# A change to a kernel

A Trainium2 kernel in Tile for eight cores. Each change is traced through the code before it is run; then its result is given, and at the end why.

## The inputs

From the reference program:

~~~python
D_MODEL = 1024
BATCH = 1
SEQ = 4096
DEPTH = 1
CTX_LEN = 256
GRID_W = 64
D_HGRN = 512
HGRN_HEADS = 4
HGRN_HEAD_DIM = D_HGRN // HGRN_HEADS
HGRN_CHUNK = 64
D_CONV = 512
CONV_WIDTH = 31
D_MIX = D_HGRN + D_CONV
SPLITS = [D_HGRN, 2 * D_HGRN, 3 * D_HGRN, 4 * D_HGRN, 5 * D_HGRN,
          5 * D_HGRN + D_CONV, 5 * D_HGRN + 2 * D_CONV]
D_IN = 5 * D_HGRN + 3 * D_CONV
EPS = 1e-6
kernel_name = "hymba_hgrn2_conformer_dit_block"
_first_inputs = setup_float32
_narrow_inputs = setup_float32
_drawn_inputs = setup_float32
def setup_float32(seed: int = 0) -> dict:
    key = jax.random.key(0)
    ks = jax.random.split(key, 20)
    nrm = jax.random.normal
    f32 = jnp.float32
    return {
        "x": nrm(ks[0], (BATCH, SEQ, D_MODEL), f32),
        "c": nrm(ks[1], (BATCH, D_MODEL), f32),
        "ctx": nrm(ks[2], (BATCH, CTX_LEN, D_MODEL), f32),
        "c_ctx": nrm(ks[3], (D_MODEL,), f32),
        "norm_g": 1.0 + 0.02 * nrm(ks[4], (DEPTH, D_MODEL), f32),
        "w_mod": 0.5 * D_MODEL ** -0.5 * nrm(ks[5], (DEPTH, D_MODEL, 3 * D_MODEL), f32),
        "b_mod": 0.02 * nrm(ks[6], (DEPTH, 3 * D_MODEL), f32),
        "w_in": D_MODEL ** -0.5 * nrm(ks[7], (DEPTH, D_MODEL, D_IN), f32),
        "lb_logits": 0.5 * nrm(ks[8], (DEPTH + 1, 2, D_HGRN), f32),
        "hgrn_norm_g": 1.0 + 0.02 * nrm(ks[9], (DEPTH, D_HGRN), f32),
        "conv_w": CONV_WIDTH ** -0.5 * nrm(ks[10], (DEPTH, CONV_WIDTH, D_CONV), f32),
        "conv_b": 0.02 * nrm(ks[11], (DEPTH, D_CONV), f32),
        "conv_ln_g": 1.0 + 0.02 * nrm(ks[12], (DEPTH, D_CONV), f32),
        "conv_ln_b": 0.02 * nrm(ks[13], (DEPTH, D_CONV), f32),
        "w_out": D_MIX ** -0.5 * nrm(ks[14], (DEPTH, D_MIX, D_MODEL), f32),
        "final_norm_g": 1.0 + 0.02 * nrm(ks[15], (D_MODEL,), f32),
    }
def setup_float32(seed=0):
    import zlib
    import numpy as np
    out = dict(_first_inputs(seed))
    spreads = {}
    factors = {'ctx': 8.0,
     'c_ctx': 8.0,
     'norm_g': 8.0,
     'b_mod': 3.95,
     'hgrn_norm_g': 28.505,
     'conv_b': 24.531,
     'conv_ln_g': 40.192,
     'conv_ln_b': 39.072,
     'final_norm_g': 8.283}
    for name, (base, spread) in spreads.items():
        noise = np.random.default_rng([zlib.crc32(name.encode()), seed]).standard_normal(out[name].shape)
        drawn = base * np.exp(spread * noise) if base else spread * noise
        out[name] = __import__('jax').numpy.asarray(drawn.astype(out[name].dtype))
    for name, factor in factors.items():
        out[name] = (out[name] * factor).astype(out[name].dtype)
    return out
def setup_float32(seed=0):
    out = dict(_narrow_inputs(seed))
    wider = {'hgrn_norm_g': 4.59, 'conv_ln_g': 4.67, 'conv_ln_b': 4.64, 'final_norm_g': 3.25}
    for name, times in wider.items():
        mean = out[name].mean()
        out[name] = (mean + times * (out[name] - mean)).astype(out[name].dtype)
    return out
def setup_float32(seed=0):
    import zlib
    import numpy as np
    out = dict(_drawn_inputs(seed))
    spreads = {}
    factors = {}
    for name, (base, spread) in spreads.items():
        noise = np.random.default_rng([zlib.crc32(name.encode()), seed]).standard_normal(out[name].shape)
        drawn = base * np.exp(spread * noise) if base else spread * noise
        out[name] = __import__('jax').numpy.asarray(drawn.astype(out[name].dtype))
    for name, factor in factors.items():
        out[name] = (out[name] * factor).astype(out[name].dtype)
    return out
def setup_inputs():
    return {k: jnp.asarray(v).astype(jnp.bfloat16) for k, v in setup_float32(0).items()}
~~~

## The kernel

This version passes the check below. Parts that the changes do not touch are left out, as marked.

~~~python
# ... lines 1 to 7 stand in the diff
)
AF = mybir.ActivationFunctionType
ALU = mybir.AluOpType
BF = mybir.dt.bfloat16
# ... lines 12 to 17 stand in the diff
    ax = ("core_a", "core_b", "hbm")
    return {
        "x": (None, ax, None),
        "w_mod": (None, None, ax),
        "b_mod": (None, ax),
    }
def kernel(tc, ins, outs):
    nc = tc.nc
    out = outs[0]
    x = ins["x"][0]
    ctx = ins["ctx"][0]
    w_in = ins["w_in"][0]
    w_out = ins["w_out"][0]
    w_mod = ins["w_mod"][0]
    V, S, G, T = nc.vector, nc.scalar, nc.gpsimd, nc.tensor
    def bcast(ap, n):
        return ap.unsqueeze(len(ap.shape)).broadcast_to([*ap.shape, n])
    bf = ml_dtypes.bfloat16
    ident_d = nc.inline_tensor(np.eye(128, dtype=np.float32).astype(bf), name="ident_c")
# ... lines 37 to 46 left out
    oh_d = nc.inline_tensor(oh, name="onehot_c")
    pid = nc.partition_id()
# ... lines 49 to 88 stand in the diff
        n = 8 if j < 3 else 7
        nc.scalar.dma_start(
            wtap[8 * j : 8 * j + n, :],
            ins["conv_w"][0, j : j + 4 * (n - 1) + 1 : 4, :],
        )
    dmask = sb.tile([128, 32], BF, name="dmask")
    nc.scalar.dma_start(dmask[:], dmask_d[:, :])
    mask = sb.tile([128, 2, 512], U8, name="mask")
    nc.scalar.dma_start(mask[:], mask_d[:, :, :])
    flags = sb.tile([128, 16], F32, name="flags")
    nc.sync.dma_start(flags[:], oh_d[bass.ds(pid, 1), :].broadcast_to([128, 16]))
    wcz = sb.tile([128, 8, 128], BF, name="wcz")
    nc.sync.dma_start(wcz[:], w_in[:, bass.ds(pid * 128 + 512, 128)].rearrange("(k p) n -> p k n", p=128))
    wcv = sb.tile([128, 8, 128], BF, name="wcv")
    nc.sync.dma_start(wcv[:], w_in[:, bass.ds((pid % 4) * 128 + 1536, 128)].rearrange("(k p) n -> p k n", p=128))
    fgrow = sb.tile([128, 1024], BF, name="fgrow")
    nc.scalar.dma_start(fgrow[:], ins["final_norm_g"].rearrange("(o d) -> o d", o=1).broadcast_to([128, 1024]))
    zer = sb.tile([1, 512], BF, name="zer")
    V.memset(zer[:], 0.0)
    epst = sb.tile([128, 1], F32, name="epst")
    V.memset(epst[:], EPS)
    ones128 = sb.tile([128, 128], BF, name="ones128")
# ... lines 111 to 151 stand in the diff
        for kk in range(2):
            k = 2 * kp + kk
            for i in range(4):
# ... lines 155 to 163 stand in the diff
        for kk in range(4):
            k = 4 * kp + kk
            for i in range(2):
                T.transpose(pt[:, kk, 128 * i : 128 * (i + 1)], cn[:, i, 128 * k : 128 * (k + 1)], ident[:])
# ... lines 168 to 255 stand in the diff
    V.tensor_tensor_scan(cP[:], onesf[:], cg[:], 0.0, ALU.mult, ALU.add)
    e1 = sb.tile([128, 256], F32, name="e1")
    V.tensor_scalar(e1[:], cP[:], cP[:, 255:256], -1.0, ALU.subtract, ALU.mult)
    e2 = sb.tile([128, 256], F32, name="e2")
    V.tensor_tensor(e2[:], cP[:], cg[:], ALU.subtract)
    V.tensor_scalar(e1[:], e1[:], flags[:, 8:9], None, ALU.mult)
    V.scalar_tensor_tensor(e1[:], e2[:], flags[:, 9:10], e1[:], ALU.mult, ALU.add)
    S.activation(e1[:], e1[:], AF.Exp)
    ckh = sb.tile([128, 256], BF, name="ckh")
    V.tensor_tensor(ckh[:], ck[:], e1[:], ALU.mult)
    pct = pmm((128, 2, 128), BF)
    for i in range(2):
        T.transpose(pct[:, i, :], ckh[:, 128 * i : 128 * (i + 1)], ident[:])
    ckT = sb.tile([128, 2, 128], BF, name="ckT")
    V.tensor_copy(ckT[:], pct[:])
# ... lines 271 to 282 stand in the diff
        return ap.rearrange("p (g e b) -> p g e b", e=2, b=B)
    for d in range(2):
        rev = d == 1
        def mi(i, n=8):
            return n - 1 - i if rev else i
# ... lines 288 to 298 stand in the diff
            p = 8 + s
            V.tensor_tensor(g4[:, :, mi(p, 16)], g4[:, :, mi(p - 1, 16)], g4[:, :, mi(p, 16)], ALU.add)
            p = 7 - s
            V.tensor_tensor(g4[:, :, mi(p, 16)], g4[:, :, mi(p + 1, 16)], g4[:, :, mi(p, 16)], ALU.subtract)
        A = sb.tile([128, 128], F32, name="A", tag="A")
        V.tensor_scalar(A[:], g4[:, :, mi(0, 16)], -1.0, None, ALU.mult)
        R = g4[:, :, mi(15, 16)]
        C = sb.tile([128, 128], F32, name="C", tag="C")
        V.tensor_tensor(C[:], A[:], R, ALU.add)
# ... lines 308 to 310 left out
        for i in range(8):
            V.tensor_tensor(P[:, :, i + 1], P[:, :, i], C3[:, :, mi(i)], ALU.add)
# ... lines 313 to 322 left out
        V.tensor_tensor(AP, A3, Ps, ALU.add)
        V.tensor_tensor(RP0[:], R3, Pe, ALU.subtract)
        V.tensor_tensor(RP, RP0[:], bcast(P[:, :, 8], 8), ALU.add)
        V.tensor_copy(tb[:, 640:656], P[:, :, 8])
        V.memset(tb[:, 0:64], 0.0)
        V.tensor_tensor(tb[:, 320:384].rearrange("p (n g) -> p n g", g=4), R3[:, :, first::2], A3[:, :, second::2], ALU.add)
        for pr in range(2):
# ... lines 330 to 333 left out
            V.tensor_tensor(tb[:, 64:128].rearrange("p (n g i) -> p n g i", g=2, i=2)[:, :, pr, :], AP[:, :, sm : sm + 2], bcast(mid, 2), ALU.subtract)
# ... lines 335 to 342 left out
        etot = sb.tile([128, 4, 5], F32, name="etot", tag="etot")
        etb = tb
        S.activation(etb[:], tb[:], AF.Exp)
        S.activation(etot[:], tot[:], AF.Exp)
        V.tensor_copy(ssend[:, 4 * d : 4 * d + 4, 128:129], etot[:, :, 4:5])
        qt = sb.tile([128, 2048], BF, name="qt", tag="qt")
        kt = sb.tile([128, 2048], BF, name="kt", tag="kt")
        for dst, sc in ((qt, 1.0), (kt, -1.0)):
            dv = dst[:].rearrange("p (b t) -> p b t", t=16)
            V.memset(dv[:, :, mi(7, 16)], 1.0)
            if not rev:
                S.activation(dv[:, :, 8:16], g4[:, :, 8:16], AF.Exp, scale=sc)
                S.activation(dv[:, :, 0:7], g4[:, :, 1:8], AF.Exp, scale=sc)
            else:
                S.activation(dv[:, :, 0:8], g4[:, :, 0:8], AF.Exp, scale=sc)
                S.activation(dv[:, :, 9:16], g4[:, :, 8:15], AF.Exp, scale=sc)
        qf = q[:].rearrange("p h t -> p (h t)")
        kf = kk[:].rearrange("p h t -> p (h t)")
        V.tensor_tensor(qt[:], qt[:], qf, ALU.mult)
        V.tensor_tensor(kt[:], kt[:], kf, ALU.mult)
        lv = {}
        k16 = sb.tile([128, 2048], BF, name="k16", tag="k16")
        V.tensor_tensor(bview(k16[:], 16)[:, :, first, :], bview(kt[:], 16)[:, :, first, :], bcast(etb[:, 320:384], 16), ALU.mult)
        G.tensor_copy(bview(k16[:], 16)[:, :, second, :], bview(kt[:], 16)[:, :, second, :])
        for B, off, m in ((32, 64, 2), (64, 128, 4)):
            for nm, src, half, o2 in (("q", qt, second, off), ("k", kt, first, off + 320)):
                dst = sb.tile([128, 1024], BF, name=f"l{nm}{B}", tag=f"l{nm}{B}")
                sv = bview(src[:], B)[:, :, half, :]
                V.tensor_tensor(
                    dst[:].rearrange("p (g i t) -> p g i t", i=m, t=16),
                    sv.rearrange("p g (i t) -> p g i t", t=16),
                    bcast(etb[:, o2 : o2 + 64].rearrange("p (g i) -> p g i", i=m), 16),
                    ALU.mult,
                )
                lv[nm, B] = dst
        q128 = sb.tile([128, 2048], BF, name="q128", tag=f"q128{d}")
        k128 = sb.tile([128, 2048], BF, name="k128", tag="k128")
        V.tensor_tensor(k128[:].rearrange("p (b t) -> p b t", t=16), kt[:].rearrange("p (b t) -> p b t", t=16), bcast(etb[:, 512:640], 16), ALU.mult)
        V.tensor_tensor(q128[:].rearrange("p (b t) -> p b t", t=16), qt[:].rearrange("p (b t) -> p b t", t=16), bcast(etb[:, 192:320], 16), ALU.mult)
        q128s.append(q128)
        khT = sb.tile([128, 4, 512], BF, name="khT", tag="khT")
        for n in range(4):
            pt = pmm((128, 512), BF)
            for h in range(4):
                T.transpose(pt[:, 128 * h : 128 * (h + 1)], k128[:, 512 * h + 128 * n : 512 * h + 128 * (n + 1)], ident[:])
            S.copy(khT[:, n, :], pt[:])
        eD = etb[:, 640:656]
        for st in range(4):
            n = mi(st, 4)
            pd = pmm()
            for h in range(4):
                T.matmul(pd[:, 128 * h : 128 * (h + 1)], lhsT=khT[:, n, 128 * h : 128 * (h + 1)], rhs=vt[:, n, 128 * h : 128 * (h + 1)], start=True, stop=True)
            for h in range(4):
                hs = slice(128 * h, 128 * (h + 1))
                dst = ssend[:, 4 * d + h, 0:128] if st == 3 else sloc[:, d, st + 1, hs]
                if st == 0:
                    S.copy(dst, pd[:, hs])
                else:
                    V.scalar_tensor_tensor(dst, sloc[:, d, st, hs], eD[:, 4 * h + n : 4 * h + n + 1], pd[:, hs], ALU.mult, ALU.add)
        for h in range(4):
# ... lines 403 to 425 stand in the diff
    tile_mesh_alltoall_device(tc, srecv[:], ssend[:], replica_groups=GROUPS)
    sdec = sb.tile([128, 8], F32, name="sdec")
    V.tensor_copy(sdec[:], srecv[:, :, 128])
    vpid = V.partition_id()
    bw = vpid // 4
    def ridx(r):
# ... lines 432 to 438 stand in the diff
        if r < 7:
            V.scalar_tensor_tensor(
                st_f[r + 1][:].unsqueeze(1),
                st_f[r][:].unsqueeze(1),
                sdec[:, bass.ds(ri, 1)],
                srecv[:, bass.ds(ri, 1), 0:128],
                ALU.mult,
                ALU.add,
# ... lines 447 to 458 stand in the diff
    for j in range(4):
        nc.scalar.dma_start(wsel[32 * j : 32 * j + 32, :, :], wT[:].rearrange("p (b r) -> p b r", r=32)[:, :, 8 * j : 8 * j + 8])
    wblk = sb.tile([128, 128, 32], BF, name="wblk", tag="w8")
    G.tensor_tensor(
        wblk[:],
        dmask[:].unsqueeze(1).broadcast_to([128, 128, 32]),
        bcast(wsel[:].rearrange("p b m -> p (b m)"), 32),
        ALU.mult,
    )
    for t in range(2):
        V.tensor_copy(
            cpad[:, t, 120 : 120 + 512].rearrange("p (r f) -> p r f", r=8),
            crecv[:, :, 64 * t : 64 * t + 64],
        )
    y = sb.tile([128, 4, 512], BF, name="y", tag="c4")
    ysend = sb.tile([128, 8, 128], BF, name="ysend")
    yrecv = sb.tile([128, 8, 128], BF, name="yrecv")
    for half, src in ((1, cpad), (0, upad)):
        X = sb.tile([128, 4, 2, 768], BF, name="X", tag="X")
        sv = src[:] if half == 1 else src[:].rearrange("p t y c -> p t (y c)")
        for g in range(4):
            for j in range(4):
                sh = 8 * j if half == 1 else j
                L = 764 if half == 0 else 736
                nc.sync.dma_start(X[32 * j : 32 * j + 32, g, :, 0:L], sv[32 * g : 32 * g + 32, :, sh : sh + L])
        for t in range(2):
            p = pmm()
            for m in range(8):
                for g in range(4):
                    b = (2 * half + t) * 4 + g
                    if half == 1:
                        rhs = X[:, g, t, 32 * m : 32 * m + 512]
                    else:
                        rhs = X[:, g, t, :].rearrange("p (y c) -> p y c", y=8)[:, :, 4 * m : 4 * m + 64]
                    T.matmul(p[32 * g : 32 * g + 32, :], lhsT=wblk[:, 8 * b + m, :], rhs=rhs, start=(m == 0), stop=(m == 7), skip_group_check=True)
            tt = 2 * half + t
            cb = col[:, 52 + tt : 53 + tt]
            if half == 1:
                V.tensor_scalar(ysend[:, :, 64 * t : 64 * t + 64], p[:].rearrange("p (r f) -> p r f", r=8), cb, None, ALU.add)
            else:
                V.tensor_scalar(y[:, tt, :], p[:], cb, None, ALU.add)
    tile_mesh_alltoall_device(tc, yrecv[:], ysend[:], replica_groups=GROUPS)
    for t in range(2):
        V.tensor_copy(
            y[:, 2 + t, :].rearrange("p (y r c) -> p y r c", y=8, r=8),
            yrecv[:, :, 64 * t : 64 * t + 64].rearrange("p r (y c) -> p y r c", y=8),
        )
    br = sb.tile([128, 8, 512], BF, name="br", tag="sig0")
    pmean = pmm()
    for t in range(4):
        T.matmul(pmean[:], lhsT=ones512[:], rhs=y[:, t, :], start=(t == 0), stop=(t == 3))
    sq = sb.tile([128, 4, 512], BF, name="sq", tag="cT")
    for t in range(4):
        V.tensor_tensor(y[:, t, :], y[:, t, :], pmean[:], ALU.subtract)
        S.activation(sq[:, t, :], y[:, t, :], AF.Square)
    pvar = pmm()
    for t in range(4):
        T.matmul(pvar[:], lhsT=ones512[:], rhs=sq[:, t, :], start=(t == 0), stop=(t == 3))
    rln = sb.tile([128, 512], BF, name="rln")
# ... lines 518 to 601 stand in the diff
~~~

## The check

Each version is built for the chip and then run in the instruction-level simulator with its race detector on. The run must end, and the outputs must be finite and agree with the reference within bounds. A version can fail by a data race, a semaphore race, a deadlock, NaN or inf, wrong values, a read of memory that it has not written, or a refusal by the build. The simulator fills memory that was never written with NaN and refuses most reads of bytes that still belong to an earlier tile. Tile gives a tile its slot at its first write; tiles of one tag take their slots in the order in which the code first writes them, while other ready work may be reordered; a deadlock over slots is found when the kernel is built. The race detector takes semaphore waits and drains, with what follows from them, as order. Queue order serves between TensorE's matmuls and transposes, except in the row-tile case below; on another engine it does not order a compute instruction's write after an earlier compute instruction's read, whatever the distance. It also counts as data races, when nothing orders them, two engines on one PSUM bank and 32-partition quadrant, reads included; two matmuls from different row tiles of one tiling mode into one bank and quadrant; and two Pool instructions in which different Q7 cores both read or both write the same 16 partitions, the cores being counted from each operand's start partition. A wait on an engine's compute instruction covers its earlier compute instructions. Most reads of SBUF or PSUM bytes last written under another tensor's name are refused, padding included.

## Change 1, to the kernel above

~~~diff
--- before.py
+++ after.py
@@ -1,7 +1,7 @@
 import numpy as np
 import ml_dtypes
 import concourse.bass as bass
-from concourse import mybir
+from concourse import libnrt, mybir
 from concourse.kernels.custom_comms.mesh import (
     tile_mesh_allgather_device,
     tile_mesh_alltoall_device,
@@ -12,6 +12,7 @@
 F32 = mybir.dt.float32
 U8 = mybir.dt.uint8
 GROUPS = [list(range(8))]
+I32 = mybir.dt.int32
 EPS = 1e-6
 LB_FLOOR = 1.2e-4
 def input_shard_spec():
@@ -49,40 +50,39 @@
     from contextlib import ExitStack
     es = ExitStack()
     sb = es.enter_context(tc.sbuf_pool(name="sb", bufs=1))
-    ps = es.enter_context(tc.psum_pool(name="ps", bufs=4))
-    pso = es.enter_context(tc.psum_pool(name="pso", bufs=4))
+    ps = es.enter_context(tc.psum_pool(name="ps", bufs=8))
     def pmm(shape=(128, 512), dt=F32):
         return ps.tile(list(shape), dt, name="mm", tag="mm")
-    def po(shape=(128, 512), dt=F32):
-        return pso.tile(list(shape), dt, name="po", tag="po")
-    vec = sb.tile([64, 128], BF, name="vec")
-    V.memset(vec[:], 0.0)
+    po = pmm
+    vec = sb.tile([32, 128], BF, name="vec")
+    vec2 = sb.tile([32, 128], BF, name="vec2")
     ident = sb.tile([128, 128], BF, name="ident")
-    nc.sync.dma_start(ident[:], ident_d[:, :])
-    nc.scalar.dma_start(vec[0:8, :], ins["c"][0].rearrange("(k p) -> k p", p=128))
+    G.memset(vec[:], 0.0)
+    nc.sync.dma_start(vec[0:8, :], ins["c"][0].rearrange("(k p) -> k p", p=128))
     nc.scalar.dma_start(vec[8:16, :], ins["c_ctx"].rearrange("(k p) -> k p", p=128))
+    wmod = sb.tile([128, 8, 384], BF, name="wmod", tag="w8")
+    nc.sync.dma_start(wmod[:], w_mod.rearrange("(k p) n -> p k n", p=128))
+    nc.scalar.dma_start(ident[:], ident_d[:, :])
     nc.scalar.dma_start(vec[16:19, :], ins["b_mod"][0].rearrange("(k p) -> k p", p=128))
     nc.scalar.dma_start(vec[24:32, :], ins["norm_g"][0].rearrange("(k p) -> k p", p=128))
-    nc.scalar.dma_start(vec[32:48, :], ins["lb_logits"].rearrange("l d (h p) -> (l d h) p", p=128))
-    nc.scalar.dma_start(vec[48:52, :], ins["hgrn_norm_g"][0].rearrange("(k p) -> k p", p=128))
-    nc.scalar.dma_start(vec[52:56, :], ins["conv_b"][0].rearrange("(k p) -> k p", p=128))
-    nc.scalar.dma_start(vec[56:60, :], ins["conv_ln_g"][0].rearrange("(k p) -> k p", p=128))
-    nc.scalar.dma_start(vec[60:64, :], ins["conv_ln_b"][0].rearrange("(k p) -> k p", p=128))
-    wmod = sb.tile([128, 8, 384], BF, name="wmod", tag="w8")
-    nc.sync.dma_start(wmod[:], w_mod.rearrange("(k p) n -> p k n", p=128))
     xt = sb.tile([128, 4, 1024], BF, name="xt", tag="xt")
     for i in range(4):
         nc.sync.dma_start(xt[:, i, :], x[128 * i : 128 * (i + 1), :])
-    ctxt = sb.tile([128, 2, 1024], BF, name="ctxt", tag="c4")
-    nc.sync.dma_start(ctxt[:], ctx.rearrange("(n p) d -> p n d", p=128))
     wg = {}
     def load_w(c):
         t = sb.tile([128, 8, 512], BF, name="wg", tag="wg", bufs=3)
         nc.sync.dma_start(t[:], w_in[:, 512 * c : 512 * (c + 1)].rearrange("(k p) n -> p k n", p=128))
         wg[c] = t
-    ORDER = [5, 6, 1, 2, 3, 0, 4, 7]
-    for c in ORDER[:3]:
-        load_w(c)
+    load_w(1)
+    nc.scalar.dma_start(vec2[0:16, :], ins["lb_logits"].rearrange("l d (h p) -> (l d h) p", p=128))
+    ctxt = sb.tile([128, 2, 1024], BF, name="ctxt", tag="c4")
+    nc.sync.dma_start(ctxt[:], ctx.rearrange("(n p) d -> p n d", p=128))
+    load_w(2)
+    load_w(0)
+    nc.scalar.dma_start(vec2[16:20, :], ins["hgrn_norm_g"][0].rearrange("(k p) -> k p", p=128))
+    nc.scalar.dma_start(vec2[20:24, :], ins["conv_b"][0].rearrange("(k p) -> k p", p=128))
+    nc.scalar.dma_start(vec2[24:28, :], ins["conv_ln_g"][0].rearrange("(k p) -> k p", p=128))
+    nc.scalar.dma_start(vec2[28:32, :], ins["conv_ln_b"][0].rearrange("(k p) -> k p", p=128))
     wtap = sb.tile([32, 512], BF, name="wtap")
     G.memset(wtap[:], 0.0)
     for j in range(4):
@@ -111,41 +111,53 @@
     V.memset(ones128[:], 1.0 / 128)
     ones512 = sb.tile([128, 128], BF, name="ones512")
     V.memset(ones512[:], 1.0 / 512)
-    pv = po((128, 64), BF)
-    T.transpose(pv[:], vec[:], ident[0:64, 0:64])
     col = sb.tile([128, 64], F32, name="col")
-    V.tensor_copy(col[:], pv[:])
+    pv = po((128, 32), BF)
+    T.transpose(pv[:], vec[:], ident[0:32, 0:32])
+    V.tensor_copy(col[:, 0:32], pv[:])
+    cth = sb.tile([128, 16], F32, name="cth")
+    S.activation(cth[:], pv[:, 0:16], AF.Tanh, scale=0.5)
     csil = sb.tile([128, 8, 2], BF, name="csil")
-    csig = sb.tile([128, 16], F32, name="csig")
-    S.activation(csig[:], col[:, 0:16], AF.Sigmoid)
-    V.tensor_tensor(csil[:], col[:, 0:16].rearrange("p (s k) -> p k s", s=2), csig[:].rearrange("p (s k) -> p k s", s=2), ALU.mult)
+    V.scalar_tensor_tensor(csil[:], cth[:].rearrange("p (s k) -> p k s", s=2), 1.0, col[:, 0:16].rearrange("p (s k) -> p k s", s=2), ALU.add, ALU.mult)
     pm = po((128, 3, 2))
     for j in range(3):
         for k in range(8):
             T.matmul(pm[:, j, :], lhsT=wmod[:, k, 128 * j : 128 * (j + 1)], rhs=csil[:, k, :], start=(k == 0), stop=(k == 7))
     mymod = sb.tile([128, 8], F32, name="mymod")
-    V.memset(mymod[:], 0.0)
-    V.tensor_tensor(mymod[:, 0:6].rearrange("p (j s) -> p j s", s=2), pm[:], bcast(col[:, 16:19], 2), ALU.add)
+    G.memset(mymod[:], 0.0)
+    V.scalar_tensor_tensor(mymod[:, 0:6].rearrange("p (j s) -> p j s", s=2), pm[:], 0.5, bcast(col[:, 16:19], 2), ALU.mult, ALU.add)
     allmod = sb.tile([128, 8, 8], F32, name="allmod")
     tile_mesh_allgather_device(tc, allmod[:], mymod[:], "R p f -> S p R f", replica_groups=GROUPS)
+    def rsqrt(ms, n):
+        it = sb.tile([128, n], I32, name="rs_i", tag="rs_i", bufs=2)
+        t = sb.tile([128, n], F32, name="rs_t", tag="rs_t", bufs=2)
+        V.tensor_scalar(it[:], ms.bitcast(I32), 1, None, ALU.arith_shift_right)
+        V.tensor_scalar(it[:], it[:], -1, 0x5F3759DF, ALU.mult, ALU.add)
+        y = it[:].bitcast(F32)
+        for _ in range(3):
+            V.tensor_tensor(t[:], y, y, ALU.mult)
+            V.scalar_tensor_tensor(t[:], t[:], -0.5, ms, ALU.mult, ALU.mult)
+            V.scalar_tensor_tensor(y, t[:], 1.5, y, ALU.add, ALU.mult)
+        return y
     mod = sb.tile([128, 24, 2], F32, name="mod")
     V.tensor_copy(mod[:].rearrange("p (r j) s -> p r (j s)", r=8), allmod[:, :, 0:6])
     scl = sb.tile([128, 8, 2], F32, name="scl")
     V.scalar_tensor_tensor(scl[:], mod[:, 8:16, :], 1.0, bcast(col[:, 24:32], 2), ALU.add, ALU.mult)
-    def norm_tile(src, dst):
-        junk = sb.tile([128, 1024], BF, name="junk", tag="scr", bufs=4)
-        ss = sb.tile([128, 1], F32, name="ss", tag="ss", bufs=4)
-        S.activation(junk[:], src, AF.Square, accum_out=ss[:])
-        r1 = sb.tile([128, 1], F32, name="r1", tag="r1", bufs=4)
-        S.activation(r1[:], ss[:], AF.Ln, scale=1.0 / 1024, bias=epst[:])
-        r2 = sb.tile([128, 1], F32, name="r2", tag="r2", bufs=4)
-        S.activation(r2[:], r1[:], AF.Exp, scale=-0.5)
-        V.tensor_scalar(dst, src, r2[:], None, ALU.mult)
+    def norm_tiles(srcs, dsts):
+        n = len(srcs)
+        ss = sb.tile([128, n], F32, name="ss", tag="ss", bufs=4)
+        for i, src in enumerate(srcs):
+            junk = sb.tile([128, 1024], BF, name="junk", tag="scr", bufs=4)
+            S.activation(junk[:], src, AF.Square, accum_out=ss[:, i : i + 1])
+        V.tensor_scalar(ss[:], ss[:], 1.0 / 1024, EPS, ALU.mult, ALU.add)
+        r = rsqrt(ss[:], n)
+        for i, (src, dst) in enumerate(zip(srcs, dsts)):
+            V.tensor_scalar(dst, src, r[:, i : i + 1], None, ALU.mult)
     xcn = sb.tile([128, 6, 1024], BF, name="xcn", tag="X")
     xn = xcn[:, 0:4, :]
     cn = xcn[:, 4:6, :]
-    for i in range(4):
-        norm_tile(xt[:, i, :], xn[:, i, :])
+    for i in (0, 2):
+        norm_tiles([xt[:, i, :], xt[:, i + 1, :]], [xn[:, i, :], xn[:, i + 1, :]])
     aT = sb.tile([128, 8, 512], BF, name="aT", tag="aT")
     for kp in range(4):
         pt = po((128, 2, 512), BF)
@@ -155,9 +167,69 @@
                 T.transpose(pt[:, kk, 128 * i : 128 * (i + 1)], xn[:, i, 128 * k : 128 * (k + 1)], ident[:])
         for kk in range(2):
             k = 2 * kp + kk
-            V.tensor_scalar(aT[:, k, :], pt[:, kk, :], scl[:, k, 0:1], mod[:, k, 0:1], ALU.mult, ALU.add)
-    for i in range(2):
-        norm_tile(ctxt[:, i, :], cn[:, i, :])
+            if kk:
+                S.activation(aT[:, k, :], pt[:, kk, :], AF.Identity, scale=scl[:, k, 0:1], bias=mod[:, k, 0:1])
+            else:
+                V.tensor_scalar(aT[:, k, :], pt[:, kk, :], scl[:, k, 0:1], mod[:, k, 0:1], ALU.mult, ALU.add)
+    def proj_ch(c, h):
+        p = pmm()
+        for k in range(8):
+            T.matmul(p[:], lhsT=wg[c][:, k, 128 * h : 128 * (h + 1)], rhs=aT[:, k, :], start=(k == 0), stop=(k == 7))
+        return p
+    def proj_tok(c, n):
+        p = pmm()
+        for k in range(8):
+            T.matmul(p[:], lhsT=aT[:, k, 128 * n : 128 * (n + 1)], rhs=wg[c][:, k, :], start=(k == 0), stop=(k == 7))
+        return p
+    pv2 = po((128, 32), BF)
+    T.transpose(pv2[:], vec2[:], ident[0:32, 0:32])
+    V.tensor_copy(col[:, 32:64], pv2[:])
+    lbd = sb.tile([128, 8], F32, name="lbd")
+    V.tensor_tensor(lbd[:], col[:, 32:40], col[:, 40:48], ALU.subtract)
+    lb = sb.tile([128, 8], F32, name="lb")
+    S.activation(lb[:], lbd[:], AF.Tanh, scale=0.5)
+    V.tensor_scalar(lb[:], lb[:], 0.5, 0.5, ALU.mult, ALU.add)
+    V.tensor_scalar(lb[:], lb[:], LB_FLOOR, None, ALU.max)
+    c1 = sb.tile([128, 8], F32, name="c1")
+    V.tensor_scalar(c1[:], lb[:], 0.5, 0.5, ALU.mult, ALU.add)
+    c2 = sb.tile([128, 8], F32, name="c2")
+    V.tensor_scalar(c2[:], lb[:], -0.5, 0.5, ALU.mult, ALU.add)
+    nc2 = sb.tile([128, 8], F32, name="nc2")
+    V.tensor_scalar(nc2[:], lb[:], 0.5, -0.5, ALU.mult, ALU.add)
+    hg2 = sb.tile([128, 4], F32, name="hg2")
+    V.tensor_scalar(hg2[:], col[:, 48:52], 0.5, None, ALU.mult)
+    tmp8 = sb.tile([128, 8], F32, name="tmp8")
+    lbm = sb.tile([128, 1], F32, name="lbm")
+    V.tensor_tensor(tmp8[:], lb[:], flags[:, 0:8], ALU.mult)
+    V.reduce_sum(lbm[:], tmp8[:], axis=mybir.AxisListType.X)
+    c1m = sb.tile([128, 1], F32, name="c1m")
+    V.tensor_scalar(c1m[:], lbm[:], 0.5, 0.5, ALU.mult, ALU.add)
+    c2m = sb.tile([128, 1], F32, name="c2m")
+    V.tensor_scalar(c2m[:], lbm[:], -0.5, 0.5, ALU.mult, ALU.add)
+    nc2m = sb.tile([128, 1], F32, name="nc2m")
+    V.tensor_scalar(nc2m[:], lbm[:], 0.5, -0.5, ALU.mult, ALU.add)
+    sig = [sb.tile([128, 4, 512], F32, name=f"sig{d}", tag=f"sig{d}") for d in range(2)]
+    kks = [sb.tile([128, 4, 512], BF, name=f"kk{d}", tag=f"kk{d}") for d in range(2)]
+    for d in range(2):
+        for h in range(4):
+            p = proj_ch(1 + d, h)
+            S.activation(sig[d][:, h, :], p[:], AF.Tanh, scale=0.5)
+        for h in range(4):
+            hd = 4 * d + h
+            V.tensor_scalar(kks[d][:, h, :], sig[d][:, h, :], nc2[:, hd : hd + 1], c2[:, hd : hd + 1], ALU.mult, ALU.add)
+            S.activation(sig[d][:, h, :], sig[d][:, h, :], AF.Ln, bias=c1[:, hd : hd + 1], scale=c2[:, hd : hd + 1])
+        load_w(3 if d == 0 else 5)
+    q = sb.tile([128, 4, 512], BF, name="q", tag="q")
+    for h in range(4):
+        p = proj_ch(0, h)
+        S.copy(q[:, h, :], p[:])
+    load_w(6)
+    vt = sb.tile([128, 4, 512], BF, name="vt")
+    for n in range(4):
+        p = proj_tok(3, n)
+        S.copy(vt[:, n, :], p[:])
+    load_w(4)
+    norm_tiles([ctxt[:, 0, :], ctxt[:, 1, :]], [cn[:, 0, :], cn[:, 1, :]])
     cT = sb.tile([128, 8, 256], BF, name="cT", tag="cT")
     for kp in range(2):
         pt = po((128, 4, 256), BF)
@@ -168,88 +240,21 @@
         for kk in range(4):
             k = 4 * kp + kk
             V.tensor_scalar(cT[:, k, :], pt[:, kk, :], scl[:, k, 1:2], mod[:, k, 1:2], ALU.mult, ALU.add)
-    lbd = sb.tile([128, 8], F32, name="lbd")
-    V.tensor_tensor(lbd[:], col[:, 32:40], col[:, 40:48], ALU.subtract)
-    lb0 = sb.tile([128, 8], F32, name="lb0")
-    S.activation(lb0[:], lbd[:], AF.Sigmoid)
-    lb = sb.tile([128, 8], F32, name="lb")
-    V.tensor_scalar(lb[:], lb0[:], LB_FLOOR, None, ALU.max)
-    olb = sb.tile([128, 8], F32, name="olb")
-    V.tensor_scalar(olb[:], lb[:], -1.0, 1.0, ALU.mult, ALU.add)
-    nolb = sb.tile([128, 8], F32, name="nolb")
-    V.tensor_scalar(nolb[:], lb[:], -1.0, None, ALU.add)
-    tmp8 = sb.tile([128, 8], F32, name="tmp8")
-    lbm = sb.tile([128, 1], F32, name="lbm")
-    V.tensor_tensor(tmp8[:], lb[:], flags[:, 0:8], ALU.mult)
-    V.reduce_sum(lbm[:], tmp8[:], axis=mybir.AxisListType.X)
-    olbm = sb.tile([128, 1], F32, name="olbm")
-    V.tensor_scalar(olbm[:], lbm[:], -1.0, 1.0, ALU.mult, ALU.add)
-    nolbm = sb.tile([128, 1], F32, name="nolbm")
-    V.tensor_scalar(nolbm[:], lbm[:], -1.0, None, ALU.add)
-    def proj_ch(c, h):
-        p = pmm()
-        for k in range(8):
-            T.matmul(p[:], lhsT=wg[c][:, k, 128 * h : 128 * (h + 1)], rhs=aT[:, k, :], start=(k == 0), stop=(k == 7))
-        return p
-    upad = sb.tile([128, 2, 8, 96], BF, name="upad")
-    G.memset(upad[:], 0.0)
-    cpad = sb.tile([128, 2, 768], BF, name="cpad")
-    G.memset(cpad[:], 0.0)
-    csend = sb.tile([128, 8, 128], BF, name="csend")
-    crecv = sb.tile([128, 8, 128], BF, name="crecv")
-    ubf = sb.tile([128, 4, 512], BF, name="ubf", tag="k16")
-    for h in (2, 3, 0, 1):
-        p = proj_ch(5, h)
-        S.copy(ubf[:, h, :], p[:])
-    for h in (2, 3, 0, 1):
-        p = proj_ch(6, h)
-        sg = sb.tile([128, 512], BF, name="sg", tag="sg", bufs=2)
-        S.activation(sg[:], p[:], AF.Sigmoid)
-        if h >= 2:
-            dst = csend[:, :, 64 * (h - 2) : 64 * (h - 1)].rearrange("p r (y c) -> p y r c", y=8)
-            a = ubf[:, h, :].rearrange("p (y r c) -> p y r c", y=8, r=8)
-            b = sg[:].rearrange("p (y r c) -> p y r c", y=8, r=8)
-        else:
-            dst = upad[:, h, :, 15:79]
-            a = ubf[:, h, :].rearrange("p (y c) -> p y c", y=8)
-            b = sg[:].rearrange("p (y c) -> p y c", y=8)
-        V.tensor_tensor(dst, a, b, ALU.mult)
-    tile_mesh_alltoall_device(tc, crecv[:], csend[:], replica_groups=GROUPS)
-    load_w(2)
-    load_w(3)
-    sig = [sb.tile([128, 4, 512], F32, name=f"sig{d}", tag=f"sig{d}") for d in range(2)]
-    for d in range(2):
-        for h in range(4):
-            p = proj_ch(1 + d, h)
-            S.activation(sig[d][:, h, :], p[:], AF.Sigmoid)
-    load_w(0)
-    load_w(4)
-    load_w(7)
     pz = pmm((128, 256))
     for k in range(8):
         T.matmul(pz[:], lhsT=wcz[:, k, :], rhs=cT[:, k, :], start=(k == 0), stop=(k == 7))
     csg = sb.tile([128, 256], F32, name="csg", tag="lq32")
-    S.activation(csg[:], pz[:], AF.Sigmoid)
+    S.activation(csg[:], pz[:], AF.Tanh, scale=0.5)
     pcv = pmm((128, 2, 128))
     for i in range(2):
         for k in range(8):
             T.matmul(pcv[:, i, :], lhsT=cT[:, k, 128 * i : 128 * (i + 1)], rhs=wcv[:, k, :], start=(k == 0), stop=(k == 7))
     cv = sb.tile([128, 2, 128], BF, name="cv")
     S.copy(cv[:], pcv[:])
-    vt = sb.tile([128, 4, 512], BF, name="vt")
-    for n in range(4):
-        p = pmm()
-        for k in range(8):
-            T.matmul(p[:], lhsT=aT[:, k, 128 * n : 128 * (n + 1)], rhs=wg[3][:, k, :], start=(k == 0), stop=(k == 7))
-        S.copy(vt[:, n, :], p[:])
-    q = sb.tile([128, 4, 512], BF, name="q", tag="q")
-    for h in range(4):
-        p = proj_ch(0, h)
-        S.copy(q[:, h, :], p[:])
     cg = sb.tile([128, 256], F32, name="cg", tag="lk32")
-    S.activation(cg[:], csg[:], AF.Ln, bias=lbm[:], scale=olbm[:])
+    S.activation(cg[:], csg[:], AF.Ln, bias=c1m[:], scale=c2m[:])
     ck = sb.tile([128, 256], F32, name="ck", tag="lq64")
-    V.tensor_scalar(ck[:], csg[:], nolbm[:], olbm[:], ALU.mult, ALU.add)
+    V.tensor_scalar(ck[:], csg[:], nc2m[:], c2m[:], ALU.mult, ALU.add)
     onesf = sb.tile([128, 256], F32, name="onesf")
     V.memset(onesf[:], 1.0)
     cP = sb.tile([128, 256], F32, name="cP", tag="lk64")
@@ -271,12 +276,40 @@
     pcs = pmm((128, 128))
     for i in range(2):
         T.matmul(pcs[:], lhsT=ckT[:, i, :], rhs=cv[:, i, :], start=(i == 0), stop=(i == 1))
+    pcsb = sb.tile([128, 128], BF, name="pcsb")
+    V.tensor_copy(pcsb[:], pcs[:])
+    upad = sb.tile([128, 2, 8, 96], BF, name="upad")
+    G.memset(upad[:], 0.0)
+    cpad = sb.tile([128, 2, 768], BF, name="cpad")
+    G.memset(cpad[:], 0.0)
+    csend = sb.tile([128, 8, 128], BF, name="csend")
+    crecv = sb.tile([128, 8, 128], BF, name="crecv")
+    ubf = sb.tile([128, 4, 512], BF, name="ubf")
+    for h in (2, 3, 0, 1):
+        p = proj_ch(5, h)
+        S.activation(ubf[:, h, :], p[:], AF.Copy, scale=0.5)
+    load_w(7)
+    for h in (2, 3, 0, 1):
+        p = proj_ch(6, h)
+        sg = sb.tile([128, 512], BF, name="sg", tag="sg", bufs=2)
+        S.activation(sg[:], p[:], AF.Tanh, scale=0.5)
+        if h >= 2:
+            dst = csend[:, :, 64 * (h - 2) : 64 * (h - 1)].rearrange("p r (y c) -> p y r c", y=8)
+            a = ubf[:, h, :].rearrange("p (y r c) -> p y r c", y=8, r=8)
+            b = sg[:].rearrange("p (y r c) -> p y r c", y=8, r=8)
+        else:
+            dst = upad[:, h, :, 15:79]
+            a = ubf[:, h, :].rearrange("p (y c) -> p y c", y=8)
+            b = sg[:].rearrange("p (y c) -> p y c", y=8)
+        V.tensor_scalar(sg[:], sg[:], 1.0, None, ALU.add)
+        V.tensor_tensor(dst, a, b, ALU.mult)
+    tile_mesh_alltoall_device(tc, crecv[:], csend[:], replica_groups=GROUPS)
     ssend = sb.tile([128, 8, 144], BF, name="ssend")
     G.memset(ssend[:], 0.0)
     srecv = sb.tile([128, 8, 144], BF, name="srecv")
-    scT = sb.tile([128, 2, 4, 512], BF, name="scT")
+    scT = sb.tile([128, 2, 4, 512], BF, name="scT", tag="scT")
     G.memset(scT[:], 0.0)
-    sloc = sb.tile([128, 2, 4, 512], BF, name="sloc")
+    sloc = sb.tile([128, 2, 4, 512], BF, name="sloc", tag="sloc")
     qcore = sb.tile([128, 8, 512], BF, name="qcore", tag="xt")
     q128s = []
     def bview(ap, B):
@@ -288,11 +321,7 @@
         first = 1 if rev else 0
         second = 1 - first
         sgd = sig[d][:]
-        kk = sb.tile([128, 4, 512], BF, name="kk", tag="khT")
-        for h in range(4):
-            hd = 4 * d + h
-            V.tensor_scalar(kk[:, h, :], sig[d][:, h, :], nolb[:, hd : hd + 1], olb[:, hd : hd + 1], ALU.mult, ALU.add)
-            S.activation(sig[d][:, h, :], sig[d][:, h, :], AF.Ln, bias=lb[:, hd : hd + 1], scale=olb[:, hd : hd + 1])
+        kk = kks[d]
         g4 = sgd.rearrange("p h (b t) -> p (h b) t", t=16)
         V.tensor_scalar(g4[:, :, mi(7, 16)], g4[:, :, mi(7, 16)], -1.0, None, ALU.mult)
         for s in range(1, 8):
@@ -403,23 +432,26 @@
             for st in range(4):
                 n = mi(st, 4)
                 ts_ = slice(512 * h + 128 * n, 512 * h + 128 * (n + 1))
-                V.tensor_scalar(qcore[:, 4 * d + h, 128 * n : 128 * (n + 1)], q128[:, ts_], etot[:, h, st : st + 1], None, ALU.mult)
+                S.activation(qcore[:, 4 * d + h, 128 * n : 128 * (n + 1)], q128[:, ts_], AF.Copy, scale=etot[:, h, st : st + 1])
         for n in range(4):
             pp = pmm()
             T.matmul(pp[:], lhsT=zer[:, 0:128], rhs=zer[:], start=True, stop=True, skip_group_check=True)
             for h in range(4):
                 b0 = 512 * h + 128 * n
-                hb = (4 * h + n) * 64
                 o = 128 * h
                 for p in range(4):
                     a = 32 * p
                     for half, lhs in ((first, kt), (second, k16)):
                         c0 = a + 16 * half
                         T.matmul(pp[a : a + 32, o + c0 : o + c0 + 16], lhsT=lhs[:, b0 + a : b0 + a + 32], rhs=qt[:, b0 + c0 : b0 + c0 + 16], start=True, stop=True, skip_group_check=True)
+                hb = (4 * h + n) * 64
                 for g in range(2):
                     sr = 64 * g + 32 * first
                     tr = 64 * g + 32 * second
                     T.matmul(pp[sr : sr + 32, o + tr : o + tr + 32], lhsT=lv["k", 32][:, hb + 32 * g : hb + 32 * g + 32], rhs=lv["q", 32][:, hb + 32 * g : hb + 32 * g + 32], start=True, stop=True, skip_group_check=True)
+            for h in range(4):
+                o = 128 * h
+                hb = (4 * h + n) * 64
                 sr, tr = 64 * first, 64 * second
                 T.matmul(pp[sr : sr + 64, o + tr : o + tr + 64], lhsT=lv["k", 64][:, hb : hb + 64], rhs=lv["q", 64][:, hb : hb + 64], start=True, stop=True, skip_group_check=True)
             V.copy_predicated(scT[:, d, n, :], mask[:, d, :], pp[:])
@@ -432,7 +464,7 @@
         return V.snap(bw * (7 - 2 * r) + r)
     sback = sb.tile([128, 8, 128], BF, name="sback")
     st_f = [sb.tile([128, 128], BF, name=f"stf{i}") for i in range(8)]
-    V.tensor_copy(st_f[0][:], pcs[:])
+    V.tensor_copy(st_f[0][:], pcsb[:])
     for r in range(8):
         ri = ridx(r)
         V.tensor_copy(sback[:, bass.ds(ri, 1), :], st_f[r][:].unsqueeze(1))
@@ -447,12 +479,32 @@
             )
     sin = sb.tile([128, 8, 128], BF, name="sin")
     tile_mesh_alltoall_device(tc, sin[:], sback[:], replica_groups=GROUPS)
-    gar = sb.tile([128, 4, 512], BF, name="gar")
-    gbr = sb.tile([128, 4, 512], BF, name="gbr", tag="q")
-    for c, dst in ((4, gar), (7, gbr)):
-        for h in range(4):
-            p = proj_ch(c, h)
-            V.tensor_copy(dst[:, h, :], p[:])
+    sga = sb.tile([128, 4, 512], BF, name="sga")
+    sgb = sb.tile([128, 4, 512], BF, name="sgb", tag="q")
+    for c, dst in ((4, sga), (7, sgb)):
+        for h in range(4):
+            p = proj_tok(c, h) if c == 4 else proj_ch(c, h)
+            S.activation(dst[:, h, :], p[:], AF.Copy, scale=1.0 if c == 4 else 0.25)
+            gth = sb.tile([128, 512], BF, name="gth", tag="sg", bufs=2)
+            S.activation(gth[:], p[:], AF.Tanh, scale=0.5)
+            V.scalar_tensor_tensor(dst[:, h, :], gth[:], 1.0, dst[:, h, :], ALU.add, ALU.mult)
+    wo2 = []
+    for i in range(2):
+        w = sb.tile([128, 4, 1024], BF, name="wo", tag="wg", bufs=3)
+        nc.sync.dma_start(w[:], w_out[512 * i : 512 * (i + 1), :].rearrange("(k p) n -> p k n", p=128))
+        wo2.append(w)
+    xt2 = sb.tile([128, 4, 1024], BF, name="xt2", tag="aT")
+    nc.sync.dma_start(xt2[:], x.rearrange("(i p) d -> p i d", p=128))
+    gtb = sb.tile([128, 8, 128], BF, name="gtb", tag="lq32")
+    V.tensor_copy(gtb[:], bcast(mod[:, 16:24, 0], 128))
+    gtrow = sb.tile([128, 1024], BF, name="gtrow", tag="lk32")
+    for k2 in range(2):
+        p = pmm()
+        for kk in range(4):
+            T.matmul(p[:, 128 * kk : 128 * (kk + 1)], lhsT=gtb[:, 4 * k2 + kk, :], rhs=ident[:], start=True, stop=True)
+        V.tensor_copy(gtrow[:, 512 * k2 : 512 * (k2 + 1)], p[:])
+    for k in range(8):
+        G.tensor_tensor(wo2[k // 4][:, k % 4, :], wo2[k // 4][:, k % 4, :], gtrow[:], ALU.mult)
     wT = sb.tile([32, 512], BF, name="wT")
     V.transpose(wT[:], wtap[:])
     wsel = sb.tile([128, 16, 8], BF, name="wsel")
@@ -518,84 +570,98 @@
     lnv = sb.tile([128, 512], F32, name="lnv", tag="scr", bufs=4)
     S.activation(lnv[:], pvar[:], AF.Ln, bias=epst[:])
     S.activation(rln[:], lnv[:], AF.Exp, scale=-0.5)
-    sga, sgb = gar, gbr
-    for t in range(4):
-        S.activation(sga[:, t, :], gar[:, t, :], AF.Silu)
-        S.activation(sgb[:, t, :], gbr[:, t, :], AF.Silu)
-        V.tensor_scalar(sga[:, t, :], sga[:, t, :], col[:, 48 + t : 49 + t], None, ALU.mult)
     for t in range(4):
         V.tensor_tensor(y[:, t, :], y[:, t, :], rln[:], ALU.mult)
-        S.activation(y[:, t, :], y[:, t, :], AF.Silu, scale=col[:, 56 + t : 57 + t], bias=col[:, 60 + t : 61 + t])
-        V.tensor_tensor(br[:, 4 + t, :], y[:, t, :], sgb[:, t, :], ALU.mult)
+        V.tensor_scalar(y[:, t, :], y[:, t, :], col[:, 56 + t : 57 + t], col[:, 60 + t : 61 + t], ALU.mult, ALU.add)
+        yth = sb.tile([128, 512], BF, name="yth", tag="sg", bufs=2)
+        S.activation(yth[:], y[:, t, :], AF.Tanh, scale=0.5)
+        V.scalar_tensor_tensor(yth[:], yth[:], 1.0, y[:, t, :], ALU.add, ALU.mult)
+        V.tensor_tensor(br[:, 4 + t, :], yth[:], sgb[:, t, :], ALU.mult)
     os_ = []
-    for h in range(4):
+    for n in range(4):
         o = po()
-        for n in range(4):
-            ns = slice(128 * n, 128 * (n + 1))
+        ns = slice(128 * n, 128 * (n + 1))
+        for h in range(4):
             hs = slice(128 * h, 128 * (h + 1))
-            T.matmul(o[:, ns], lhsT=vt[:, n, hs], rhs=scT[:, 0, n, hs], start=(n == 0), stop=False, skip_group_check=True)
-            T.matmul(o[:, ns], lhsT=vt[:, n, hs], rhs=scT[:, 1, n, hs], start=False, stop=False, skip_group_check=True)
             qs = slice(512 * h + 128 * n, 512 * h + 128 * (n + 1))
+            T.matmul(o[:, hs], lhsT=scT[:, 0, n, hs], rhs=vt[:, n, hs], start=(h == 0), stop=False, skip_group_check=True)
+            T.matmul(o[:, hs], lhsT=scT[:, 1, n, hs], rhs=vt[:, n, hs], start=False, stop=False, skip_group_check=True)
             if n > 0:
-                T.matmul(o[:, ns], lhsT=sloc[:, 0, n, hs], rhs=q128s[0][:, qs], start=False, stop=False, skip_group_check=True)
+                T.matmul(o[:, hs], lhsT=q128s[0][:, qs], rhs=sloc[:, 0, n, hs], start=False, stop=False, skip_group_check=True)
             if n < 3:
-                T.matmul(o[:, ns], lhsT=sloc[:, 1, 3 - n, hs], rhs=q128s[1][:, qs], start=False, stop=False, skip_group_check=True)
+                T.matmul(o[:, hs], lhsT=q128s[1][:, qs], rhs=sloc[:, 1, 3 - n, hs], start=False, stop=False, skip_group_check=True)
         os_.append(o)
-    for h in range(4):
-        o = os_[h]
-        T.matmul(o[:], lhsT=sin[:, h, :], rhs=qcore[:, h, :], start=False, stop=False, skip_group_check=True)
-        T.matmul(o[:], lhsT=sin[:, 4 + h, :], rhs=qcore[:, 4 + h, :], start=False, stop=True, skip_group_check=True)
-        osq = sb.tile([128, 512], BF, name="osq", tag="scr", bufs=4)
-        S.activation(osq[:], o[:], AF.Square)
-        pms = pmm()
-        T.matmul(pms[:], lhsT=ones128[:], rhs=osq[:], start=True, stop=True)
-        ro = sb.tile([128, 512], F32, name="ro", tag="scr", bufs=4)
-        S.activation(ro[:], pms[:], AF.Ln, bias=epst[:])
-        S.activation(ro[:], ro[:], AF.Exp, scale=-0.5)
-        V.tensor_tensor(br[:, h, :], o[:], ro[:], ALU.mult)
-        V.tensor_tensor(br[:, h, :], br[:, h, :], sga[:, h, :], ALU.mult)
-    wo2 = []
-    for i in range(2):
-        w = sb.tile([128, 4, 1024], BF, name="wo", tag="wg", bufs=3)
-        nc.sync.dma_start(w[:], w_out[512 * i : 512 * (i + 1), :].rearrange("(k p) n -> p k n", p=128))
-        wo2.append(w)
-    xt2 = sb.tile([128, 4, 1024], BF, name="xt2", tag="aT")
-    nc.sync.dma_start(xt2[:], x.rearrange("(i p) d -> p i d", p=128))
-    gtb = sb.tile([128, 8, 128], BF, name="gtb", tag="lq32")
-    V.tensor_copy(gtb[:], bcast(mod[:, 16:24, 0], 128))
-    gtrow = sb.tile([128, 1024], BF, name="gtrow", tag="lk32")
-    for k2 in range(2):
-        p = pmm()
-        for kk in range(4):
-            T.matmul(p[:, 128 * kk : 128 * (kk + 1)], lhsT=gtb[:, 4 * k2 + kk, :], rhs=ident[:], start=True, stop=True)
-        V.tensor_copy(gtrow[:, 512 * k2 : 512 * (k2 + 1)], p[:])
-    for k in range(8):
-        G.tensor_tensor(wo2[k // 4][:, k % 4, :], wo2[k // 4][:, k % 4, :], gtrow[:], ALU.mult)
-    gath = nc.dram_tensor("gath", [4, 8, 128, 1024], BF)
-    mine = [nc.dram_tensor(f"mine{i}", [128, 1024], BF) for i in range(4)]
-    for i in range(4):
+    fins = []
+    obs = []
+    for n in range(4):
+        o = os_[n]
+        ns = slice(128 * n, 128 * (n + 1))
+        ss4 = sb.tile([128, 4], F32, name="ss4", tag="ss4", bufs=2)
+        for h in range(4):
+            hs = slice(128 * h, 128 * (h + 1))
+            for d in range(2):
+                T.matmul(o[:, hs], lhsT=qcore[:, 4 * d + h, ns], rhs=sin[:, 4 * d + h, :], start=False, stop=(d == 1), skip_group_check=True)
+            junk = sb.tile([128, 512], BF, name="oj", tag="sg", bufs=2)
+            S.activation(junk[:, 0:128], o[:, hs], AF.Square, accum_out=ss4[:, h : h + 1])
+        V.tensor_scalar(ss4[:], ss4[:], 1.0 / 128, EPS, ALU.mult, ALU.add)
+        r = rsqrt(ss4[:], 4)
+        bra = sb.tile([128, 512], BF, name="bra", tag="bra", bufs=2)
+        for h in range(4):
+            hs = slice(128 * h, 128 * (h + 1))
+            V.scalar_tensor_tensor(bra[:, hs], o[:, hs], r[:, h : h + 1], sga[:, n, hs], ALU.mult, ALU.mult)
+        pt = pmm((128, 512), BF)
+        for h in range(4):
+            hs = slice(128 * h, 128 * (h + 1))
+            T.transpose(pt[:, hs], bra[:, hs], ident[:])
+            S.activation(br[:, h, ns], pt[:, hs], AF.Copy, scale=hg2[:, h : h + 1])
         hp = []
         ss = sb.tile([128, 2], F32, name="fss", tag="fss", bufs=2)
         for c in range(2):
             p = pmm()
             cs = slice(512 * c, 512 * (c + 1))
-            T.matmul(p[:], lhsT=ident[:], rhs=xt2[:, i, cs], start=True, stop=False)
-            for k in range(8):
-                T.matmul(p[:], lhsT=br[:, k, 128 * i : 128 * (i + 1)], rhs=wo2[k // 4][:, k % 4, cs], start=False, stop=(k == 7))
-            junk = sb.tile([128, 512], BF, name="fj", tag="scr", bufs=4)
+            T.matmul(p[:], lhsT=ident[:], rhs=xt2[:, n, cs], start=True, stop=False)
+            for k in (4, 5, 6, 7, 0, 1, 2, 3):
+                T.matmul(p[:], lhsT=br[:, k, ns], rhs=wo2[k // 4][:, k % 4, cs], start=False, stop=(k == 3))
+            junk = sb.tile([128, 512], BF, name="fj", tag="sg", bufs=2)
             S.activation(junk[:], p[:], AF.Square, accum_out=ss[:, c : c + 1])
             hp.append(p)
         s1 = sb.tile([128, 1], F32, name="s1", tag="s1", bufs=2)
         V.tensor_tensor(s1[:], ss[:, 0:1], ss[:, 1:2], ALU.add)
-        S.activation(s1[:], s1[:], AF.Ln, scale=1.0 / 1024, bias=epst[:])
-        s2 = sb.tile([128, 1], F32, name="s2", tag="s2", bufs=2)
-        S.activation(s2[:], s1[:], AF.Exp, scale=-0.5)
+        V.tensor_scalar(s1[:], s1[:], 1.0 / 1024, EPS, ALU.mult, ALU.add)
+        r = rsqrt(s1[:], 1)
         ob = sb.tile([128, 1024], BF, name="ob", tag="scr", bufs=4)
         for c in range(2):
             cs = slice(512 * c, 512 * (c + 1))
-            V.scalar_tensor_tensor(ob[:, cs], hp[c][:], s2[:], fgrow[:, cs], ALU.mult, ALU.mult)
-        nc.sync.dma_start(mine[i][:, :], ob[:])
-        tile_mesh_allgather_device(tc, gath[i].rearrange("r p d -> (r p d)"), mine[i][:, :], replica_groups=GROUPS)
-        for r in range(8):
-            nc.sync.dma_start(out[0, 512 * r + 128 * i : 512 * r + 128 * (i + 1), :], gath[i, r])
+            V.scalar_tensor_tensor(ob[:, cs], hp[c][:], r[:, 0:1], fgrow[:, cs], ALU.mult, ALU.mult)
+        obs.append(ob)
+    for i, tags in enumerate((("X", "scT"), ("sloc", "xt"), ("sig1", "w8"), ("kk0", "kk1", "qt", "kt"))):
+        w = 8 // len(tags)
+        fins.append([sb.tile([128, w, 1024], BF, name=f"fin{i}{t}", tag=t) for t in tags])
+    with tc.collective(replica_groups=GROUPS, shared_outs=[t[:] for f in fins for t in f], sems=4) as cc:
+        for arm in tc.SwitchCoreId([mybir.EngineType.Pool], n=128):
+            r = arm.logical % 8
+            base = arm.logical - r
+            def phys(k):
+                return libnrt.logical_to_physical_core_id(base + k, arm.node_id_4)
+            dst = libnrt.PhysicalAddress.from_phys(phys(0), node_id=arm.node_id_4)
+            total = sum(libnrt.get_dma_mask_from_physical(phys(k), phys(0)).bit_count() for k in range(8))
+            for i in range(4):
+                w = 8 // len(fins[i])
+                cc.remote_dma(
+                    fins[i][r // w][:, r % w, :],
+                    obs[i][:],
+                    remote_sem=cc.sems[i],
+                    pid=dst.pnc,
+                    routing_id=dst.rid,
+                    dma_engine_mask=libnrt.get_dma_mask_from_physical(phys(r), phys(0)),
+                )
+            if r == 0:
+                for i in range(4):
+                    cc.wait_inc(cc.sems[i], total, acquire=[t[:] for t in fins[i]])
+    with tc.If(pid == 0):
+        for i in range(4):
+            w = 8 // len(fins[i])
+            for j, t in enumerate(fins[i]):
+                src = out[0].rearrange("(r i p) d -> i p r d", i=4, p=128)
+                nc.sync.dma_start(src[i][:, w * j : w * (j + 1), :], t[:])
     es.close()
~~~

### Trace

1. The diff, hunk by hunk.
- Imports and `I32`: no memory.
- Pools: `ps` grows to 8 bufs, `pso` goes, `po = pmm`, and all PSUM tiles share tag `mm`.
- `vec` splits into `vec` and `vec2`; the weight loads are reordered.
- Modulation uses Tanh; `rsqrt` is new (tags `rs_i`, `rs_t`); `norm_tiles` replaces `norm_tile`.
- Gates 1, 2, q and v move ahead of the context branch; `kks` gets tags `kk0`, `kk1`.
- `pcsb` is new; the conv gate moves after the context state; `ubf` loses tag `k16`.
- The `qcore` scaling goes to ScalarE; the 64-wide score matmuls get a loop of their own.
- `sga`/`sgb` are gated on evacuation; `wo2`, `xt2` and `gtrow` move up.
- The HGRN output is token-major; the tail sends `obs` to core 0's `fins` (reused tags), and core 0 stores.

2. PSUM slots: can eight shared slots lock? The longest holders are `os_`, four tiles. With n = 0 there are `pt` (fifth), `hp` (sixth, seventh). At n = 1 `pt` is the eighth, and `hp` needs freed slots: `os_[0]` ended at the `bra` reads, `pt` at the `br` copies, the old `hp` at `ob`. None of those waits on a later `mm` tile. `pcs`, which would have been held across the scan, is emptied by `V.tensor_copy(pcsb[:], pcs[:])`. No cycle.

3. Constants. Is every row of `vec2` written? Rows 0:16, 16:20, 20:24, 24:28 and 28:32 come from five DMAs, all 32 rows. `vec` rows 19:24 come from `G.memset`. The transposes read 32 partitions and write [128, 32]; `col[:, 32:64]` is filled before `lbd`, `hg2` and the conv biases read it. The old column numbers still hold.

4. Algebra of the gates. `csil = (tanh(c/2)+1)*c` is twice SiLU, and `pm * 0.5` halves it. With s = tanh(z/2), `c1 + c2*s` = (1+lb)/2 + (1-lb)/2*s = lb + (1-lb)*sigmoid, and `nc2*s + c2` is one minus that. The log argument stays at or above lb, floored at 1.2e-4. `kks` reads `sig` before the in-place Ln, and Tile tracks that write after read. `ubf` is halved, `sg` gets +1: u*sigmoid. `sga` is twice SiLU and `hg2` holds the half; `sgb` at 0.25 gives half a SiLU against the doubled `yth`. All factors cancel.

5. `rsqrt`: does fp32 arithmetic on int32 spoil it? The shift is a bit operation, exact by the Trainium skill's Vector scalar page. The next op, `-1` and `0x5F3759DF`, runs in fp32, so the seed loses low bits, about 64 of 2^23 in the mantissa. Three Newton steps `t = y*y; t = -0.5*t*ms; y = (t+1.5)*y` absorb that. `r` lives in an `rs_i` slot until its last reader, and bufs=2 suffices since each call uses one. `ms` is positive through EPS.

6. Weights, tag `wg` with three bufs. Writes go 1, 2, 0, 3, 5, 6, 4, 7, wo, wo. Load 3 waits for gate 1's matmuls, which come earlier; 5 for gate 2's; 6 for q; 4 for `vt`; 7 for gate 5's. The two `wo` tiles follow the gates 6, 4 and 7. No reader stands behind a later write. `xt2` takes `aT`'s slot after `proj_tok(4, n)` and `proj_ch(7, h)`.

7. Scores. Moving the 64-wide matmul behind all h leaves the regions as they were: `hb` is recomputed, operands have 128 rows, and outputs stay in `o`'s own 128 columns. No new row tile appears.

8. Output matmuls. In `os_[0]` h = 0 starts with `start=True`, clearing the bank's bits; h = 1 to 3 find their columns clear and overwrite, then add. For n = 0 `sloc[:, 0]` is skipped, for n = 3 `sloc[:, 1]`; n = 2 uses `sloc[:, 0, 2]` and `sloc[:, 1, 1]`. `lhsT=scT[s, t]`, `rhs=vt[s, ch]` gives [t, ch]. The later `sin` matmuls add. ScalarE's Square reads `o[:, hs]` between TensorE writes into the same bank; Tile serialises same-bank pairs of two engines within a tensor. `br` is transposed back to channel-major.

9. `scr` and `sg`. Four `ob` tiles stay live for the collective, on `scr` with four bufs. Is another `scr` tile written after the first `ob`? `oj` and `fj` are on `sg`, and `lnv` is earlier. Exactly four slots, four holders.

10. The tail. Each of `X` (12288 B), `scT`, `sloc`, `xt`, `sig1` and `w8` (8192 B each) holds [128, 4, 1024]; the last four tags hold 4096 B each for [128, 2, 1024]. Core r writes `fins[i][r // w][:, r % w, :]`: r = 0 goes to tile 0 row 0, r = 5 with w = 4 to tile 1 row 1, r = 7 with w = 2 to tile 3 row 1. `total` sums the eight senders' mask bits, each `sems[i]` serves one i, and `wait_inc` acquires those tiles. `shared_outs` names them, so their slots are claimed against this core's own last readers. The store maps p, r, i to token 512r + 128i + p. Only core 0 writes `out` now; whether other cores' copies are examined is not shown.

11. Space. Growth: `kk0`/`kk1` 8192, `ubf` 4096, `bra` 2048, small tiles near 600. Printed tags run to: through `scr` 65056, `X` 77344, `aT` 85536, `sig` 102272, `kk` 110464, `vt` 118656, `cT` and the four `l` tags 130944, `ubf` 150144, `sloc` 173184, `k128` 198880, `khT` 202976, `sga` 213248, `bra` and the last small ones about 221.9 thousand bytes. The omitted `tb`, `P` and kin add some four thousand, so about 225.8 thousand. Against 224 KiB (229376) it fits; against 208 KiB (212992), the SBUF page's figure after the software descriptor ring, it does not. No printed DMA is issued from GpSimd as a plain DMA, and whether the ring is reserved here is not printed. This stays open and is the main threat.

12. ScalarE `AF.Copy` with a pointer scale (`etot`, `hg2`): the Trainium skill allows per-partition pointer scales, and names special operand handling for Copy without forbidding one.

13. Weighing. No unordered access, slot cycle or wrong factor was found. Ranked risks: a build refusal over space, then an unwritten `out` on cores 1 to 7. The riskiest new access is the remote write into the reused `fins` slots, closed by `shared_outs=[t[:] for f in fins for t in f]` with the `acquire` in `wait_inc`. The edits are consistent with each other in scale and slot counts, so the forecast is a pass, with the space total as the reservation.

Verdict before the run: it passes the check (chance of passing: 60 in 100).

### Result

The version was refused by the build.

~~~text
ValueError: Not enough space for pool "sb" with 220.40625 kb per partition, max_allocated=0 in MemoryType.SB. There was 207.8740234375 kb per partition left
Pool allocated at kernel.py:63
~~~

## Trying a fix

Step 11 already found this: its open reservation is the fault. The build wants 220.40625 kb for pool "sb" where 207.8740234375 kb are left, so 12.53 kb too much. The repair shares slots between disjoint lifetimes: `kks`, `ubf` and `sga` each hold a slot alone.

~~~diff
--- before.py
+++ after.py
@@ -210,5 +210,5 @@
     V.tensor_scalar(nc2m[:], lbm[:], 0.5, -0.5, ALU.mult, ALU.add)
     sig = [sb.tile([128, 4, 512], F32, name=f"sig{d}", tag=f"sig{d}") for d in range(2)]
-    kks = [sb.tile([128, 4, 512], BF, name=f"kk{d}", tag=f"kk{d}") for d in range(2)]
+    kks = [sb.tile([128, 4, 512], BF, name=f"kk{d}", tag=f"q128{d}") for d in range(2)]
     for d in range(2):
         for h in range(4):
@@ -285,5 +285,5 @@
     csend = sb.tile([128, 8, 128], BF, name="csend")
     crecv = sb.tile([128, 8, 128], BF, name="crecv")
-    ubf = sb.tile([128, 4, 512], BF, name="ubf")
+    ubf = sb.tile([128, 4, 512], BF, name="ubf", tag="k16")
     for h in (2, 3, 0, 1):
         p = proj_ch(5, h)
@@ -480,5 +480,5 @@
     sin = sb.tile([128, 8, 128], BF, name="sin")
     tile_mesh_alltoall_device(tc, sin[:], sback[:], replica_groups=GROUPS)
-    sga = sb.tile([128, 4, 512], BF, name="sga")
+    sga = sb.tile([128, 4, 512], BF, name="sga", tag="k128")
     sgb = sb.tile([128, 4, 512], BF, name="sgb", tag="q")
     for c, dst in ((4, sga), (7, sgb)):
@@ -635,5 +635,5 @@
             V.scalar_tensor_tensor(ob[:, cs], hp[c][:], r[:, 0:1], fgrow[:, cs], ALU.mult, ALU.mult)
         obs.append(ob)
-    for i, tags in enumerate((("X", "scT"), ("sloc", "xt"), ("sig1", "w8"), ("kk0", "kk1", "qt", "kt"))):
+    for i, tags in enumerate((("X", "scT"), ("sloc", "xt"), ("sig1", "w8"), ("khT", "k16", "qt", "kt"))):
         w = 8 // len(tags)
         fins.append([sb.tile([128, w, 1024], BF, name=f"fin{i}{t}", tag=t) for t in tags])
~~~

Four slots of 4096 bytes go, 16 kb in all, leaving 204.40625 kb, about 3.5 kb below the limit. Each `kks` tile is last read into `kt` before its direction's `q128` is written; `ubf` ends before `k16`, and `k128` before `sga`. The `fins` tags `khT` and `k16` are idle after the scores. The sharing adds only backward waits. The size error may have hidden a fault in the untested tail or the `AF.Copy` pointer scales. Chance of passing: 64 in 100.

The patched version passed the check.

The run confirms that the total now fits and that no other fault shows; the patched version was not run on a chip. The patch cures the fault for the check. It adds waits: `sga` waits for `k128`'s last transposes and `k16` for `ubf`'s readers. No hunk was tested alone. The cause's "each hold a slot alone" is false for `kks`: `fins[3]` shares `kk0` and `kk1`.

## Why change 1 failed

In a pool whose tiles take no `offset=`, every tag keeps its own bytes, its largest tile times its `bufs`, for as long as the pool is open, here the whole kernel, and their sum must fit what SBUF leaves. The SBUF page of the Trainium skill puts that at about 208 KiB of 224, after the 16 KiB descriptor scratch. Before the change, `kk` shared tag `khT` and `ubf` shared `k16`, and there was no `bra`: 14336 bytes less.

On a chip. The build refuses this version, so no program exists and nothing reaches a chip.

The trace in hindsight. Step 11 went wrong in its verdict and not in its sum. It reached "about 225.8 thousand" bytes; the message's 220.40625 KiB is 225696. It also quoted the right limit, about 208 KiB, and said that the total does not fit there. It then set that aside with "whether the ring is reserved here is not printed", and cited that no plain DMA is issued from GpSimd. That assumed that the scratch is kept only for kernels that use it. The SBUF page's size table subtracts it without such a condition, and the budget in the message agrees to within about 0.13 KiB.

Step 13 then ranked this refusal first among the risks, yet kept it as a mere reservation to a forecast of a pass.

Step 13's other risk, `out` unwritten on cores 1 to 7, stands in the patched version too: no hunk touches `with tc.If(pid == 0)`, and the check accepted it.

To carry over. When a change adds tags or buffers to an SBUF pool or enlarges its tiles, and no tile takes `offset=`, add up all open SBUF pools per partition, each tag at its largest tile times its `bufs`, and compare the sum with about 208 KiB, the usable figure, whether or not the kernel issues DMAs from GpSimd. A sum beyond that figure should decide the forecast.
